# Block placement of the chunk-inverse products (levels X, N, NT): row half, column half and PSUM bank per head, with the copies that read them

A Trainium2 kernel in raw Bass, reviewed for correctness before it was run.

## The reference

~~~python
import jax, jax.numpy as jnp
from jax import lax
import numpy as np
D_MODEL = 1024
BATCH = 1
SEQ = 512
DEPTH = 1
C_CONV = 512
CONV_WIDTH = 31
RW_HEADS = 8
RW_HEAD_DIM = 64
RW_WIDTH = RW_HEADS * RW_HEAD_DIM
LORA_W = 32
LORA_A = 32
LORA_G = 96
N_BRANCH = 2
PK_HEADS = 8
PK_DIM = 256
PK_HALF = PK_DIM // 2
N_KEYS = 128
N_EXPERTS = N_KEYS * N_KEYS
PK_TOPK = 16
EXPERT_BLOCK = 128
NORM_EPS = 1e-6
LN_EPS = 1e-5
GN_EPS = 64e-5
COL_CONV = 2 * C_CONV
COL_RKV = 3 * RW_WIDTH
COL_LORA = LORA_W + LORA_A + LORA_G
COL_GATE = N_BRANCH * D_MODEL
D_IN = COL_CONV + COL_RKV + COL_LORA + COL_GATE
kernel_name = 'hybrid_conv_rwkv7_peer_block'
def rmsnorm(x, g):
    xf = x.astype(jnp.float32)
    y = xf * lax.rsqrt(jnp.mean(xf * xf, axis=-1, keepdims=True) + NORM_EPS)
    return (y * g.astype(jnp.float32)).astype(x.dtype)
def token_shift_lerp(z, mu):
    prev = jnp.pad(z, ((0, 0), (1, 0), (0, 0)))[:, :-1]
    return z + (prev - z) * mu
def conv_branch(u, dw, dw_b, ln_g, ln_b, pw, pw_b):
    a, b = jnp.split(u, 2, axis=-1)
    glu = a * jax.nn.sigmoid(b)
    y = lax.conv_general_dilated(
        glu, dw.reshape(CONV_WIDTH, 1, C_CONV).astype(glu.dtype),
        window_strides=(1,), padding=[(CONV_WIDTH - 1, 0)],
        dimension_numbers=('NWC', 'WIO', 'NWC'),
        feature_group_count=C_CONV) + dw_b
    yf = y.astype(jnp.float32)
    mean = jnp.mean(yf, axis=-1, keepdims=True)
    var = jnp.mean(jnp.square(yf - mean), axis=-1, keepdims=True)
    yn = (yf - mean) * lax.rsqrt(var + LN_EPS) * ln_g.astype(jnp.float32) + ln_b.astype(jnp.float32)
    yn = jax.nn.silu(yn).astype(u.dtype)
    return yn @ pw + pw_b
def rwkv7_branch(u, mu, w0, w2, a0, a2, g2, k_k, k_a, r_k, gn_g, gn_b, w_o):
    bsz, s = u.shape[0], u.shape[1]
    u = token_shift_lerp(u, mu)
    r, k, v, lw, la, lg = jnp.split(
        u, [RW_WIDTH, 2 * RW_WIDTH, 3 * RW_WIDTH,
            3 * RW_WIDTH + LORA_W, 3 * RW_WIDTH + LORA_W + LORA_A], axis=-1)
    w = -jax.nn.softplus(-(w0 + jnp.tanh(lw) @ w2)) - 0.5
    decay = jnp.exp(-jnp.exp(w.astype(jnp.float32)))
    a = jax.nn.sigmoid(a0 + la @ a2)
    g = jax.nn.sigmoid(lg) @ g2
    kk = k * k_k
    k = k * (1 + (a - 1) * k_a)
    def heads(t):
        return t.reshape(bsz, s, RW_HEADS, RW_HEAD_DIM).astype(jnp.float32)
    r_h, k_h, v_h, a_h, w_h, kk_h = map(heads, (r, k, v, a, decay, kk))
    kk_h = kk_h / jnp.maximum(jnp.linalg.norm(kk_h, axis=-1, keepdims=True), 1e-12)
    def step(state, inp):
        r_t, w_t, k_t, v_t, kk_t, a_t = inp
        sa = jnp.einsum('bhvk,bhk->bhv', state, -kk_t)
        state = (state * w_t[:, :, None, :]
                 + sa[..., None] * (kk_t * a_t)[:, :, None, :]
                 + v_t[..., None] * k_t[:, :, None, :])
        return state, jnp.einsum('bhvk,bhk->bhv', state, r_t)
    def time_major(t):
        return jnp.moveaxis(t, 1, 0)
    s0 = jnp.zeros((bsz, RW_HEADS, RW_HEAD_DIM, RW_HEAD_DIM), jnp.float32)
    _, y = lax.scan(step, s0, (time_major(r_h), time_major(w_h), time_major(k_h),
                               time_major(v_h), time_major(kk_h), time_major(a_h)))
    y = jnp.moveaxis(y, 0, 1)
    mean = jnp.mean(y, axis=-1, keepdims=True)
    var = jnp.mean(jnp.square(y - mean), axis=-1, keepdims=True)
    yn = ((y - mean) * lax.rsqrt(var + GN_EPS)
          * gn_g.reshape(RW_HEADS, RW_HEAD_DIM).astype(jnp.float32)
          + gn_b.reshape(RW_HEADS, RW_HEAD_DIM).astype(jnp.float32))
    bonus = jnp.sum(r_h * k_h * r_k.astype(jnp.float32), axis=-1, keepdims=True) * v_h
    o = (yn + bonus).reshape(bsz, s, RW_WIDTH).astype(u.dtype) * g
    return o @ w_o
def peer_ffn(h, w_q, keys, u_tab, v_tab):
    bsz, s, d = h.shape
    q = (h @ w_q).reshape(bsz, s, PK_HEADS, PK_DIM).astype(jnp.float32)
    kf = keys.astype(jnp.float32)
    s1 = jnp.einsum('bshd,hnd->bshn', q[..., :PK_HALF], kf[:, 0])
    s2 = jnp.einsum('bshd,hnd->bshn', q[..., PK_HALF:], kf[:, 1])
    v1, i1 = lax.top_k(s1, PK_TOPK)
    v2, i2 = lax.top_k(s2, PK_TOPK)
    cand = (v1[..., :, None] + v2[..., None, :]).reshape(bsz, s, PK_HEADS, PK_TOPK * PK_TOPK)
    best, c = lax.top_k(cand, PK_TOPK)
    e1 = jnp.take_along_axis(i1, c // PK_TOPK, axis=-1)
    e2 = jnp.take_along_axis(i2, c % PK_TOPK, axis=-1)
    expert = e1 * N_KEYS + e2
    gate = jax.nn.softmax(best, axis=-1)
    n_tok = bsz * s
    nb = n_tok // EXPERT_BLOCK
    hk = PK_HEADS * PK_TOPK
    xb = h.reshape(nb, EXPERT_BLOCK, d)
    eb = expert.reshape(nb, EXPERT_BLOCK, hk)
    gb = gate.reshape(nb, EXPERT_BLOCK, hk).astype(h.dtype)
    def block(args):
        xt, et, gt = args
        u_sel = jnp.take(u_tab, et, axis=0)
        act = jax.nn.gelu(jnp.einsum('tkd,td->tk', u_sel, xt), approximate=False)
        v_sel = jnp.take(v_tab, et, axis=0)
        return jnp.einsum('tk,tkd->td', gt * act, v_sel)
    out = lax.map(block, (xb, eb, gb))
    return out.reshape(bsz, s, d)
def setup_inputs(seed: int = 0) -> dict:
    key = jax.random.key(seed)
    ks = jax.random.split(key, 40)
    f32 = jnp.float32
    L = DEPTH
    def nrm(k, shape, std):
        return jax.random.normal(k, shape, f32) * std
    def ones_noise(k, shape, base=1.0):
        return base + 0.05 * jax.random.normal(k, shape, f32)
    return {
        'x': jax.random.normal(ks[0], (BATCH, SEQ, D_MODEL), f32),
        'norm_mix_g': ones_noise(ks[1], (L, D_MODEL)),
        'w_in': nrm(ks[2], (L, D_MODEL, D_IN), D_MODEL ** -0.5),
        'conv_dw': nrm(ks[3], (L, CONV_WIDTH, C_CONV), CONV_WIDTH ** -0.5),
        'conv_dw_b': nrm(ks[4], (L, C_CONV), 0.02),
        'conv_ln_g': ones_noise(ks[5], (L, C_CONV)),
        'conv_ln_b': nrm(ks[6], (L, C_CONV), 0.02),
        'conv_pw': nrm(ks[7], (L, C_CONV, D_MODEL), C_CONV ** -0.5),
        'conv_pw_b': nrm(ks[8], (L, D_MODEL), 0.02),
        'rw_mu': jax.random.uniform(ks[9], (L, COL_RKV + COL_LORA), f32),
        'rw_w0': jax.random.uniform(ks[10], (L, RW_WIDTH), f32, -5.0, -1.0),
        'rw_w2': nrm(ks[11], (L, LORA_W, RW_WIDTH), 0.3 * LORA_W ** -0.5),
        'rw_a0': nrm(ks[12], (L, RW_WIDTH), 0.1),
        'rw_a2': nrm(ks[13], (L, LORA_A, RW_WIDTH), LORA_A ** -0.5),
        'rw_g2': nrm(ks[14], (L, LORA_G, RW_WIDTH), LORA_G ** -0.5),
        'rw_k_k': ones_noise(ks[15], (L, RW_WIDTH), 0.85),
        'rw_k_a': ones_noise(ks[16], (L, RW_WIDTH)),
        'rw_r_k': nrm(ks[17], (L, RW_HEADS, RW_HEAD_DIM), 0.1),
        'rw_gn_g': ones_noise(ks[18], (L, RW_WIDTH)),
        'rw_gn_b': nrm(ks[19], (L, RW_WIDTH), 0.02),
        'rw_w_o': nrm(ks[20], (L, RW_WIDTH, D_MODEL), RW_WIDTH ** -0.5),
        'w_out': nrm(ks[21], (L, D_MODEL, D_MODEL), D_MODEL ** -0.5),
        'norm_ffn_g': ones_noise(ks[22], (L, D_MODEL)),
        'peer_wq': nrm(ks[23], (L, D_MODEL, PK_HEADS * PK_DIM), D_MODEL ** -0.5),
        'peer_keys': nrm(ks[24], (L, PK_HEADS, 2, N_KEYS, PK_HALF), PK_HALF ** -0.5),
        'peer_u': nrm(ks[25], (L, N_EXPERTS, D_MODEL), D_MODEL ** -0.5),
        'peer_v': nrm(ks[26], (L, N_EXPERTS, D_MODEL), 0.25),
        'norm_f_g': ones_noise(ks[27], (D_MODEL,)),
    }
def reference(x, norm_mix_g, w_in, conv_dw, conv_dw_b, conv_ln_g, conv_ln_b, conv_pw, conv_pw_b,
              rw_mu, rw_w0, rw_w2, rw_a0, rw_a2, rw_g2, rw_k_k, rw_k_a, rw_r_k, rw_gn_g, rw_gn_b,
              rw_w_o, w_out, norm_ffn_g, peer_wq, peer_keys, peer_u, peer_v, norm_f_g):
    for l in range(DEPTH):
        h = rmsnorm(x, norm_mix_g[l])
        proj = h @ w_in[l]
        u_conv, u_rw, gate_logits = jnp.split(
            proj, [COL_CONV, COL_CONV + COL_RKV + COL_LORA], axis=-1)
        y_conv = conv_branch(u_conv, conv_dw[l], conv_dw_b[l], conv_ln_g[l], conv_ln_b[l],
                             conv_pw[l], conv_pw_b[l])
        y_rw = rwkv7_branch(u_rw, rw_mu[l], rw_w0[l], rw_w2[l], rw_a0[l], rw_a2[l], rw_g2[l],
                            rw_k_k[l], rw_k_a[l], rw_r_k[l], rw_gn_g[l], rw_gn_b[l], rw_w_o[l])
        g_conv, g_rw = jnp.split(jax.nn.sigmoid(gate_logits), 2, axis=-1)
        x = x + (g_conv * y_conv + g_rw * y_rw) @ w_out[l]
        h = rmsnorm(x, norm_ffn_g[l])
        x = x + peer_ffn(h, peer_wq[l], peer_keys[l], peer_u[l], peer_v[l])
    return rmsnorm(x, norm_f_g)
_drawn_inputs = setup_inputs
def setup_inputs(seed=0):
    import zlib
    import numpy as np
    out = dict(_drawn_inputs(seed))
    spreads = {}
    factors = {'conv_dw_b': 3.136,
     'conv_ln_b': 4.842,
     'conv_pw_b': 3.677,
     'rw_w2': 5.589,
     'rw_a0': 3.529,
     'rw_k_k': 12.095,
     'rw_gn_g': 3.119,
     'rw_gn_b': 15.329,
     'conv_ln_g': 3.101,
     'norm_ffn_g': 3.207}
    for name, (base, spread) in spreads.items():
        noise = np.random.default_rng([zlib.crc32(name.encode()), seed]).standard_normal(out[name].shape)
        drawn = base * np.exp(spread * noise) if base else spread * noise
        out[name] = __import__('jax').numpy.asarray(drawn.astype(out[name].dtype))
    for name, factor in factors.items():
        out[name] = (out[name] * factor).astype(out[name].dtype)
    return out
~~~

## The kernel before

This version passed the check below.

Parts that the change does not touch are left out, as marked.

~~~python
from contextlib import ExitStack
import numpy as np
import concourse.bass as bass
from concourse import mybir
F32 = mybir.dt.float32
F32R = mybir.dt.float32r
U32 = mybir.dt.uint32
ALU = mybir.AluOpType
ACT = mybir.ActivationFunctionType
AX = mybir.AxisListType
P = 128
D, T = 1024, 512
DC = D // P
CB = 512 // P
TAPS = 31
HEADS, HD = 8, 64
CHUNK = 64
TT = T // P
LW, LA, LG = 32, 32, 96
PKH, TOPK, NK = 8, 16, 128
NORM_EPS, LN_EPS, GN_EPS = 1e-6, 1e-5, 64e-5
C_ID, C_M1024, C_M512, C_HEAD1, C_CENTER, C_IOTA = range(6)
NCONST = 6
S_STRICT, S_INCL, S_E1, S_E1TI, S_E2, S_E4, S_E8, S_E16, S_E32, S_ID = range(10)
NSMALL = 10
VEC = [("gmix", DC), ("dw", CB * TAPS), ("dwb", CB), ("lng", CB), ("lnb", CB), ("pwb", DC), ("mu", 12),
       ("mua", 1), ("mub", 1), ("w0", CB), ("a0", CB), ("kk", CB), ("ka", CB), ("rk", CB), ("gng", CB),
       ("gnb", CB), ("gffn", DC), ("eps", 3)]
VOFF = {}
# ... lines 30 to 33 left out
NVEC = _o
W_CONV, W_GATE, W_P, W_OUT, W_Q = 12, 20, 36, 44, 52
NW = 68
WRAW, WSPL = 4, 2
KRV = "krv"
DECAY = float(np.exp(-0.5))
G = 4
PRE = 2
NG = NK // G
DT = TT - 1
TD = DT * P
T_W = 32
NTB = TD // T_W
WI = TD // (2 * T_W)
NPRE = PRE * NG
PRE_W = 4 * WI
PRE_T = NPRE - PRE_W
SR = 8
RING = (191, 195, 199, 203, 149, 153, 169, 173)
POOL_V = ()
POOL_HOT = 2
KB = 1024
def build(nc, xT, consts, smalls, sels, reset, vecs, wlora, wall, w2a2, g2, keysT, uT, u_tab, v_tab, gfrow,
# ... lines 57 to 182 left out
    ssq = at("ssq", 186.5, [P, TT])
    rtok = at("rtok", 11.5, [P, TT])
    rsf = at("rsf", 186.5625, [P, TT])
    gfb = at("gfb", 36, [P, D])
    yo = at("yo", 12, [P, TT, D])
    sqj = at("sqj", 28, [P, D])
    def C(i):
        return cst[:, i, :]
    def vc(name, i=0, n=1, rows=P):
        o = VOFF[name] + i
        return vec[0:rows, o:o + n]
    def bc1(a, n):
        return a.unsqueeze(2).broadcast_to([P, a.shape[1], n, a.shape[2]])
    def bc2(a, n):
        return a.unsqueeze(3).broadcast_to([P, a.shape[1], a.shape[2], n])
    def bc(col, n):
        return col.unsqueeze(2).broadcast_to([P, col.shape[1], n])
    def small(i):
        return sml[:, i, :].unsqueeze(1).unsqueeze(1).broadcast_to([P, 2, CB, HD])
    def heads(a):
        return a.rearrange("p (q c) n -> p q c n", q=2)
    def by_chunk(a, t):
        return a[:, :, t * P:(t + 1) * P].rearrange("p c (q n) -> p q c n", n=CHUNK)
    def half(q):
        return slice(HD * q, HD * q + HD)
    def tile(t):
        return slice(t * P, (t + 1) * P)
    with ExitStack() as ctx:
        def sem(name):
            return ctx.enter_context(nc.semaphore(name))
        units = [ctx.enter_context(nc.psum_tensor(f"unit{i}", [P, 2, 512], F32)) for i in range(4)]
        bank = [units[i // 2][:, i % 2, :] for i in range(8)]
        filled = [sem(f"bank{i}_filled") for i in range(8)]
        taken = [sem(f"bank{i}_taken") for i in range(8)]
        turn = {}
        fills, takes = [0] * 8, [0] * 8
        s_cst, s_lora, s_small, s_keys = (sem(n) for n in
                                          ["cst_loaded", "lora_loaded", "small_loaded", "keys_loaded"])
        s_x = [sem(f"x{i}_loaded") for i in range(2)]
        sum_grown = sem("sum_grown")
        w_loaded = [sem(f"w{i}_loaded") for i in range(WRAW)]
        wh_ready, wl_ready = sem("wh_ready"), sem("wl_ready")
        wloh_ready, wlol_ready = sem("wloh_ready"), sem("wlol_ready")
        dve_order, pool_order = sem("dve_order"), sem("pool_order")
        h_new, h_high, h_split = sem("h_new"), sem("h_high"), sem("h_split")
        sq_ready = sem("sq_ready")
        xg_high, xg_split = sem("xg_high"), sem("xg_split")
        zero_ready = sem("zero_ready")
        lerp_part, lora_part, lora_ready = (sem(n) for n in [
            "lerp_part", "lora_part", "lora_ready"])
        kk_squared, kk_root, knorm_ready = sem("kk_squared"), sem("kk_root"), sem("knorm_ready")
        cum_ready, exps_ready, affine_ready, rr_ready = (sem(n) for n in [
            "cum_ready", "exps_ready", "affine_ready", "rr_ready"])
        rk_ready, feats_ready, bonus_ready = (sem(n) for n in [
            "rk_ready", "feats_ready", "bonus_ready"])
# ... lines 238 to 266 left out
        def wait_low(eng, q, g):
            mine = [x for x in range(G) if (x in POOL_V) == (g in POOL_V)]
            eng.wait_ge(vl_pool if g in POOL_V else vl_dve, len(mine) * q + mine.index(g) + 1)
        def wait_filled(eng, name):
            eng.wait_ge(filled[turn[name][0]], turn[name][1])
# ... lines 272 to 277 left out
        def ps(name):
            return bank[turn[name][0]]
        def pu(name):
            return units[turn[name][0] // 2]
        @block.tensor
        def _(pe):
# ... lines 284 to 301 left out
            def units_free():
                for b in range(6):
                    if takes[b]:
                        pe.wait_ge(taken[b], takes[b])
            def mm(out, lhsT, rhs, start=True, stop=True):
                return pe.matmul(out, lhsT, rhs, start=start, stop=stop, skip_group_check=True)
            def mm3(out, lH, lL, rH, rL, first, last):
# ... lines 309 to 320 left out
            def mean_square(name, b, total, nth):
                o = begin(name, b)
                pe.wait_ge(sum_grown, (nth + 1) * DC)
                mm(o[:, :], C(C_M1024), total[:, :]).then_inc(filled[b], 1)
            def first_half(n):
                o = begin(f"w{n}", 6 + n % 2)
# ... lines 327 to 348 left out
            def key_norms():
                u = begin_unit("knorm")
                pe.wait_ge(kk_squared, CB)
                for t in range(TT):
                    for i in range(CB):
                        last = mm(u[:, 0, t * HEADS:(t + 1) * HEADS], sqk[:, i, tile(t)], sel[:, i, :],
                                  t == 0 and i == 0, t == TT - 1 and i == CB - 1)
                last.then_inc(fill_sem("knorm"), 1)
            def to_channels(o, col):
                for i in range(CB):
                    for q in range(2):
                        hd = q * CB + i
                        last = mm(o[half(q), i * P:(i + 1) * P], col[:, hd:hd + 1].broadcast_to([P, HD]), C(C_ID))
                return last
            def low_rank(t):
                u = begin_unit(f"zw{t}", f"za{t}")
                for i in range(CB):
                    cols = slice(i * P, (i + 1) * P)
                    last_w = mm(u[:, 0, cols], w2a2_s[0:LW, cols], lwa[0:LW, tile(t)])
                    last_a = mm(u[:, 1, cols], w2a2_s[LW:LW + LA, cols], lwa[LW:LW + LA, tile(t)])
                last_w.then_inc(fill_sem(f"zw{t}"), 1)
                last_a.then_inc(fill_sem(f"za{t}"), 1)
# ... lines 371 to 374 left out
            def products(t, which):
                f = {"n": nkt, "b": bh, "k": kh, "r": r_in[:, :, tile(t)]}
                names = ((("M", "n", "b"), ("MT", "b", "n")), (("ak", "k", "n"), ("rb", "b", "r")),
                         (("rq", "k", "r"),))[which]
                u = begin_unit(*[f"{name}{t}" for name, _, _ in names], *([f"rk{t}"] if which == 2 else []))
                pe.wait_ge(feats_ready, t + 1)
                for k, (name, l, r) in enumerate(names):
                    for i in range(CB):
                        cols = slice(256 * k + HD * i, 256 * k + HD * i + HD)
                        for q, p in ((0, 0), (1, 1), (0, 1), (1, 0)):
                            last = mm(u[half(p), q, cols], f[l][half(q), i, half(p)], f[r][half(q), i, half(p)])
                    last.then_inc(fill_sem(f"{name}{t}"), 1)
                if which == 2:
                    for k in range(2):
                        last = mm(u[:, k, 256:512], C(C_HEAD1), pk[:, 2 * k:2 * k + 2, :])
                    last.then_inc(fill_sem(f"rk{t}"), 1)
            def token_major(t):
                pe.wait_ge(feats_ready, t + 1)
                for parts in ((("nktT", nkt), ("vT", v_in[:, :, tile(t)])), (("beT", be), ("keT", ke))):
                    u = begin_unit(*[f"{name}{t}" for name, _ in parts])
                    for k, (name, src) in enumerate(parts):
                        for i in range(CB):
                            last = pe.transpose(u[:, k, i * P:(i + 1) * P], src[:, i, :], C(C_ID))
                        last.then_inc(fill_sem(f"{name}{t}"), 1)
            def by_head(o, l, r, n=HD):
                for hd in range(HEADS):
                    for p in range(2):
                        last = mm(o[half(p), hd * n:(hd + 1) * n], l[half(p), hd, :], r[half(p), hd, :])
                return last
            def masked_value(a, b):
                u = begin_unit(f"MV{a}", f"MV{b}")
                for k, t in enumerate((a, b)):
                    wait_taken(pe, f"vT{t}")
                    wait_taken(pe, f"ak{t}")
                    by_head(u[:, k, :], mak[t % 2], v_tok[t % 2]).then_inc(fill_sem(f"MV{t}"), 1)
            def level_x(lv, a, b):
                u = begin_unit(f"X{lv}_{a}", f"X{lv}_{b}")
                for k, t in enumerate((a, b)):
                    if lv:
                        wait_taken(pe, f"N{lv - 1}_{t}")
                    else:
                        wait_taken(pe, f"rk{t}")
                    by_head(u[:, k, :], lt[t % 2], nn[t % 2]).then_inc(fill_sem(f"X{lv}_{t}"), 1)
            def level_n(lv, a, b):
                if lv == 4:
                    u = begin_unit(f"NT4_{a}", f"NT4_{b}")
                    for k, t in enumerate((a, b)):
                        wait_taken(pe, f"X4_{t}")
                        wait_taken(pe, f"NT3_{t}")
                        by_head(u[:, k, :], xx[t % 2], nt[t % 2]).then_inc(fill_sem(f"NT4_{t}"), 1)
                    return
                for t in (a, b):
                    u = begin_unit(f"N{lv}_{t}", f"NT{lv}_{t}")
                    wait_taken(pe, f"X{lv}_{t}")
                    if lv:
                        wait_taken(pe, f"NT{lv - 1}_{t}")
                    by_head(u[:, 0, :], nt[t % 2], xx[t % 2]).then_inc(fill_sem(f"N{lv}_{t}"), 1)
                    by_head(u[:, 1, :], xx[t % 2], nt[t % 2]).then_inc(fill_sem(f"NT{lv}_{t}"), 1)
            def solved(t):
                u = begin_unit(f"WS{t}")
                wait_taken(pe, f"NT4_{t}")
                wait_taken(pe, f"nktT{t}")
                wait_taken(pe, f"MV{t}")
                for k in range(2):
                    for hd in range(4):
                        for p in range(2):
                            last = mm(u[half(p), k, hd * P:(hd + 1) * P], nt[t % 2][half(p), 4 * k + hd, :],
                                      nm[t % 2][half(p), 4 * k + hd, :])
                last.then_inc(fill_sem(f"WS{t}"), 1)
            def transfer(t):
                s = t % 2
                u = begin_unit(f"at{t}", f"rt{t}")
                wait_taken(pe, f"WS{t}")
                wait_taken(pe, f"beT{t}")
                wait_taken(pe, f"rb{t}")
                for i in range(CB):
                    for p, q in ((0, 0), (1, 1), (0, 1), (1, 0)):
                        hd = q * CB + i
                        last = mm(u[half(q), p, i * P:(i + 1) * P], ws[s][half(p), hd, 0:HD], bm[s][half(p), hd, :])
                last.then_inc(fill_sem(f"at{t}"), 2)
            def inputs(t):
                s = t % 2
                u = begin_unit(f"B{t}", f"Y{t}")
                wait_taken(pe, f"keT{t}")
                wait_taken(pe, f"rq{t}")
                for i in range(CB):
                    for n in range(4):
                        for p, q in ((0, 0), (1, 1), (0, 1), (1, 0)):
                            hd = q * CB + i
                            o = u[half(q), p, 256 * (n % 2) + i * HD:256 * (n % 2) + (i + 1) * HD]
                            l, r = ((ke_tok[s][half(p), hd, :], v_tok[s][half(p), hd, :]),
                                    (v_tok[s][half(p), hd, :], mrk[s][half(p), hd, :]),
                                    (bm[s][half(p), hd, 0:HD], ws[s][half(p), hd, HD:]),
                                    (ws[s][half(p), hd, HD:], bm[s][half(p), hd, HD:]))[n]
                            last = mm(o, l, r, i == 0 and n == 0, i == CB - 1 and n == 3)
                last.then_inc(fill_sem(f"B{t}"), 2)
            def state_of(c):
# ... lines 472 to 476 left out
            def chain(c):
# ... lines 478 to 481 left out
                for i in range(CB):
                    for q in range(2):
                        last = mm(u[half(q), 0, i * HD:(i + 1) * HD], trans[t % 2][half(q), p, i, :], s_[half(q), i, :])
                last.then_inc(fill_sem(f"CH{c}"), 1)
            def state_out(t):
                u = begin_unit(f"SR{t}")
                wait_taken(pe, f"rt{t}")
                for p in range(2):
# ... lines 490 to 492 left out
                    for i in range(CB):
                        for q in range(2):
                            o = i * P + p * CHUNK
                            last = mm(u[half(q), 0, o:o + CHUNK], s_[half(q), i, :],
                                      r_in[half(q), i, t * P + p * CHUNK:t * P + (p + 1) * CHUNK])
                last.then_inc(fill_sem(f"SR{t}"), 1)
            def centre(t):
                u = begin_unit(f"gc{t}")
                wait_taken(pe, f"SR{t}")
                mm(u[:, 0, :], C(C_CENTER), yt[:, :, tile(t)]).then_inc(fill_sem(f"gc{t}"), 1)
            def group_square(t):
                u = begin_unit(f"gv{t}")
# ... lines 505 to 558 left out
            masked_value(0, 1)
            def level(lv, n, a, b, beside=()):
                level_x(lv, a, b)
                first_half(n)
# ... lines 563 to 633 left out
            for d in range(DC):
                n = W_P + d
                pe.wait_ge(wl_ready, n + 1)
                for name, b, c0, xH, xL, ready, per in ((f"pw{d}", 2 * (d % 2), 0, cyH, cyL, cy_ready, 1),
                                                        (f"wo{d}", 2 * (d % 2) + 1, CB, oH, oL, o_ready, 0)):
                    o = begin(name, b)
                    for c in range(CB):
                        if d == 0:
                            pe.wait_ge(ready, c + 1 if per else TT)
                        last = mm3(o[:, :], wH[:, n % WSPL, c0 + c, :], wL[:, n % WSPL, c0 + c, :],
                                   xH[:, c, :], xL[:, c, :], c == 0, c == CB - 1)
# ... lines 645 to 753 left out
        def _(sp):
            for i in range(2):
                half = slice(i * DC // 2, (i + 1) * DC // 2)
                sp.dma_start(xin[:, half, :], xT[:, half, :]).then_inc(s_x[i], 16)
            sp.dma_start(cst[:, :, :], consts).then_inc(s_cst, 16)
            sp.dma_start(sml[:, :, :], smalls).then_inc(s_cst, 16)
# ... lines 760 to 784 left out
            def store_g(n, s):
                sp.wait_ge(gelu_ready, n + 3)
                dst = g_dram[n] if isinstance(n, int) else g_dram[bass.ds(n, 1)].rearrange("n p t -> p (n t)")
                sp.dma_start(dst, ge[:, s, :]).then_inc(g_stored[s], 16)
            wait_filled(sp, f"wo{DC - 1}")
            for j in range(4):
# ... lines 791 to 850 left out
        def _(act):
# ... lines 852 to 861 left out
            def split_h(n):
# ... lines 863 to 865 left out
                if n >= WSPL:
                    wait_filled(act, wjob(n - WSPL))
                fn(wH[:, n % WSPL, :, :], wraw[:, n % WRAW, :, :], ACT.Copy).then_inc(wh_ready, 1)
            for c in range(DC):
                if c % (DC // 2) == 0:
# ... lines 871 to 874 left out
            act.wait_ge(s_lora, 16)
            fn(wloH[:, :, :], wlo[:, :, :], ACT.Copy).then_inc(wloh_ready, 1)
            wait_filled(act, "ms1")
            act.wait_ge(s_cst, 80)
# ... lines 879 to 881 left out
            for c in range(DC):
                act.wait_ge(h_new, c + 1)
                fn(hH[:, c, :], h[:, c, :], ACT.Copy).then_inc(h_high, 1)
            act.wait_ge(zero_ready, 1)
            for name, dst, n, col in (("lora_a", lwa, LW + LA, 12), ("lora_b", lgs, LG, 13)):
                wait_filled(act, name)
                fn(dst[0:n, :], ps(name)[0:n, :], ACT.Copy, scale=omu[0:n, col:col + 1]).then_inc(lora_part, 1)
            wait_taken(act, "lora_a")
            fn(lwa[0:LW, :], lwa[0:LW, :], ACT.Tanh).then_inc(lora_ready, 1)
# ... lines 891 to 918 left out
            for n in range(W_CONV):
                wait_filled(act, f"w{n}")
                dst = {"k": k_in, "r": r_in, "v": v_in}[KRV[n // CB]]
                fn(dst[:, n % CB, :], ps(f"w{n}")[:, :], ACT.Copy, scale=omu[:, n:n + 1]).then_inc(lerp_part, 1)
                split_h(n + 2)
                if n == 3:
# ... lines 925 to 940 left out
                    k = n - W_GATE
                    if k >= 2:
                        act.wait_ge(gate_stored[k % 2], 16 * (k // 2))
                    fn(gst[:, k % 2, :], ps(f"w{n}")[:, :], ACT.Sigmoid).then_inc(take_sem(f"w{n}"), 1)
                elif n % 2 == 0:
                    if n > W_CONV:
                        wait_taken(act, f"w{n - 1}")
                    fn(sgb[:, :], ps(f"w{n}")[:, :], ACT.Sigmoid).then_inc(take_sem(f"w{n}"), 1)
                split_h(n + 2)
            def token_copies(t):
                s = t % 2
                for k, (name, dst) in enumerate((("nktT", nm[s][:, :, 0:HD]), ("vT", v_tok[s][:, :, :]),
                                                 ("beT", bm[s][:, :, 0:HD]), ("keT", ke_tok[s][:, :, :]))):
                    wait_filled(act, f"{name}{t}")
                    fn(heads(dst), pu(f"{name}{t}")[:, k % 2, :].rearrange("p (c q n) -> p q c n", q=2, n=HD),
                       ACT.Copy).then_inc(take_sem(f"{name}{t}"), 1)
            def value_copies(a, b):
                for k, t in enumerate((a, b)):
                    wait_filled(act, f"MV{t}")
                    fn(nm[t % 2][:, :, HD:], pu(f"MV{t}")[:, k, :].rearrange("p (c n) -> p c n", n=HD),
                       ACT.Copy).then_inc(take_sem(f"MV{t}"), 1)
            def inverse_copies(lv, a, b):
                for i, t in enumerate((a, b)):
                    for k, (name, dst) in enumerate((("N", nn), ("NT", nt))):
                        if lv == 4 and name == "N":
                            continue
                        wait_filled(act, f"{name}{lv}_{t}")
                        fn(dst[t % 2][:, :, :].rearrange("p a b -> p (a b)"),
                           pu(f"{name}{lv}_{t}")[:, i if lv == 4 else k, :], ACT.Copy).then_inc(
                               take_sem(f"{name}{lv}_{t}"), 1)
            def solved_copy(t):
                wait_filled(act, f"WS{t}")
                fn(ws[t % 2][:, :, :].rearrange("p a b -> p (a b)"), pu(f"WS{t}")[:, :, :].rearrange("p a b -> p (a b)"),
                   ACT.Copy).then_inc(take_sem(f"WS{t}"), 1)
            def input_copies(t):
                wait_filled(act, f"Y{t}")
                fn(bst[t % 2][:, :, :, :].rearrange("p a b c -> p a (b c)"), pu(f"B{t}")[:, :, 0:256],
                   ACT.Copy).then_inc(take_sem(f"B{t}"), 1)
                wait_taken(act, f"rk{t}")
                fn(by_chunk(yt, t), pu(f"Y{t}")[:, :, 256:].rearrange("p q (c n) -> p q c n", n=CHUNK),
                   ACT.Copy).then_inc(take_sem(f"Y{t}"), 1)
            def bonus_shift(t):
                wait_taken(act, f"rk{t}")
                for i in range(CB):
                    last = fn(bonus[:, i, tile(t)], bonus[:, i, tile(t)], ACT.Identity, bias=vc("gnb", i))
                last.then_inc(bonus_ready, 1)
            def centred(t):
                wait_filled(act, f"gc{t}")
                if t:
                    wait_filled(act, f"gv{t - 1}")
                src = pu(f"gc{t}")[:, 0, :].rearrange("p (c n) -> p c n", n=P)
                fn(gsq[:, :, :], src, ACT.Square).then_inc(ysq_ready, 1)
                fn(yt[:, :, tile(t)], src, ACT.Copy).then_inc(take_sem(f"gc{t}"), 1)
            def group_root(t):
                wait_filled(act, f"gv{t}")
                fn(gdev[:, t, :], pu(f"gv{t}")[:, 0, 0:HEADS], ACT.Sqrt, bias=vc("eps", 2), scale=1.0 / HD).then_inc(
                    take_sem(f"gv{t}"), 1)
            def o_split(t):
                wait_taken(act, f"gg{t}")
                fn(oH[:, :, tile(t)], yt[:, :, tile(t)], ACT.Copy).then_inc(o_high, 1)
            decay_and_a(1)
            r_scaled(1)
# ... lines 1003 to 1067 left out
            wait_filled(act, "cvar")
            fn(cdev[:, :], pu("cvar")[:, 0, 0:TT], ACT.Sqrt, bias=vc("eps", 1)).then_inc(take_sem("cvar"), 1)
            group_root(2)
            centred(3)
# ... lines 1072 to 1082 left out
            for i in range(CB):
                act.wait_ge(cy_swish, i + 1)
                fn(cyH[:, i, :], cy[:, i, :], ACT.Copy).then_inc(cy_high, 1)
            o_split(3)
            after_fill(34)
            after_fill(35)
            for d in range(DC):
                wait_filled(act, f"wo{d}")
                split_h(W_P + d + 2)
                act.wait_ge(mixed, d + 1)
                fn(mixH[:, d, :], mm_[:, d % 2, :], ACT.Copy).then_inc(mix_high, 1)
            for d in range(DC):
                wait_filled(act, f"wout{d}")
                split_h(W_OUT + d + 2)
                wait_taken(act, f"wout{d}")
                fn(xgH[:, d, :], x1[:, d, :], ACT.Copy, scale=vc("gffn", d)).then_inc(xg_high, 1)
                if d >= 2:
                    act.wait_ge(sum_grown, DC + d - 1)
                fn(sq2[:, d % 2, :], x1[:, d, :], ACT.Square).then_inc(sq_ready, 1)
            fn(identr[:, :], C(C_ID), ACT.Copy).then_inc(ident_ready, 1)
            for m in range(2 * PKH):
                wait_filled(act, f"q{m}")
                if m >= 2:
                    wait_filled(act, f"sc{m - 2}")
                fn(qt[:, m % 2, :], ps(f"q{m}")[:, :], ACT.Copy).then_inc(take_sem(f"q{m}"), 1)
                split_h(W_Q + m + 2)
                if m == 0:
                    wait_filled(act, "ms2")
                    root(rs2[:, :], "ms2", 0).then_inc(take_sem("ms2"), 1)
                elif 2 <= m < DC + 2:
                    act.wait_ge(h_new, DC + m - 1)
                    fn(h2H[:, m - 2, :], h2f[:, m - 2, :], ACT.Copy).then_inc(h_high, 1)
                if m == 2 * PKH - 2:
                    act.wait_ge(wl_ready, NW)
                    act.wait_ge(u_loaded[0], 16)
                    fn(uH[:, 0, :, :], uraw[:, 0, :, :], ACT.Copy).then_inc(uh_ready, 1)
            wait_filled(act, "rt")
            fn(rtok[:, :], ps("rt")[:, 0:TT], ACT.Copy).then_inc(take_sem("rt"), 1)
            for name, dst in (("ht", h2T), ("xs", accs)):
                for k in range(2):
                    wait_filled(act, f"{name}{k}")
                    fn(dst[:, k * 512:(k + 1) * 512], ps(f"{name}{k}")[:, :], ACT.Copy).then_inc(
                        take_sem(f"{name}{k}"), 1)
            def u_high(n, lap, slot):
                act.wait_ge(u_loaded[slot], 16 * lap + 16)
                if not (isinstance(n, int) and n < 2):
                    act.wait_ge(scores_done, n - 1)
                fn(uH[:, slot % 2, :, :], uraw[:, slot, :, :], ACT.Copy).then_inc(uh_ready, 1)
            def gelu(n, s):
                act.wait_ge(scores_done, n + 1)
# ... lines 1133 to 1150 left out
            def across_copy(j, name):
                wait_filled(act, name)
                fn(et[:, j, :], ps(name)[:, 0:TD], ACT.Copy).then_inc(take_sem(name), 1)
            last = PRE_T // 4 - 1
            before_gelu(last, 0)
# ... lines 1156 to 1170 left out
            def w_batches(i, j):
                for b in range(4):
                    act.wait_ge(wmm_done, 4 + 16 * i + 4 * j + b + 1)
                    o = 4 * (4 * (j % 2) + b)
                    fn(wst[:, j // 2, :, o:o + 4].rearrange("p e t -> p t e"),
                       bank[6 + b % 2][:, :].rearrange("p (t e) -> p t e", t=4), ACT.Copy).then_inc(wst_ready, 1)
            def beside_w(i, first):
                for j in range(4):
# ... lines 1179 to 1188 left out
            def a_high(q, g):
                act.wait_ge(act_ready, G * q + g + 1 + G)
                act.wait_ge(unit_done, G * q + g + 1)
                fn(aH[:, g, :], af[:, g % 2, :], ACT.Copy).then_inc(ah_ready, 1)
            def v_high(q, g):
                act.wait_ge(v_loaded[g], 16 * q + 16)
                act.wait_ge(unit_done, G * q + g + 1)
                fn(vH[:, g, :], vraw[:, g, :], ACT.Copy).then_inc(vh_ready, 1)
            def own_gelu(q, s):
                act.wait_ge(act_ready, G * q + s + 3)
# ... lines 1199 to 1239 left out
        def _(dve):
# ... lines 1241 to 1245 left out
            def after(mark=None):
                dve.wait_ge(dve_order, mark or count[0])
            tt, tsc, stt = dve.tensor_tensor, dve.tensor_scalar, dve.scalar_tensor_tensor
            def split_l(n):
# ... lines 1250 to 1279 left out
            split_l(1)
            def lerp(name, dst, n, mu, part, nth, done):
                dve.wait_ge(part, nth)
                stt(dst[:, 1:], ps(name)[0:n, 0:T - 1], mu, dst[:, 1:], ALU.mult, ALU.add).then_inc(done, 1)
            lerp("lora_a", lwa[0:LW + LA, :], LW + LA, vc("mua", 0, 1, LW + LA), lora_part, 1, take_sem("lora_a"))
            lerp("lora_b", lgs[0:LG, :], LG, vc("mub", 0, 1, LG), lora_part, 2, take_sem("lora_b"))
# ... lines 1286 to 1294 left out
            def key_unit(t):
                dve.wait_ge(affine_ready, t + 1)
                wait_filled(dve, f"knb{t}")
                stt(flat(kn[:, :, :]), flat(kn[:, :, :]), -1.0, pu(f"knb{t}")[:, 0, :], ALU.mult, ALU.mult).then_inc(
                    take_sem(f"knb{t}"), 1)
            def features_b(t):
# ... lines 1301 to 1325 left out
            for n in range(W_CONV):
# ... lines 1327 to 1329 left out
                if n == 4:
                    wait_filled(dve, "knorm")
                    tsc(flat(knorm[:, :, :]), pu("knorm")[:, 0, 0:TT * HEADS], 1e-24, None, ALU.max).then_inc(
                        take_sem("knorm"), 1)
                elif n == 5:
# ... lines 1335 to 1345 left out
            def taps(k):
                for i, j in tap_order[done_taps[0]:done_taps[0] + k]:
                    done_taps[0] += 1
                    if j == 0:
                        wait_taken(dve, f"w{W_CONV + 2 * i + 1}")
                        ins = tsc(cy[:, i, :], glu[:, i, 0:T], vc("dw", i * TAPS), vc("dwb", i), ALU.mult, ALU.add)
                    else:
                        after(last_tap[i])
                        ins = stt(cy[:, i, :], glu[:, i, j:j + T], vc("dw", i * TAPS + j), cy[:, i, :],
                                  ALU.mult, ALU.add)
                    if j < TAPS - 1:
                        last_tap[i] = tick(ins)
                    else:
                        ins.then_inc(conv_out, 1)
            def after_fill(n):
# ... lines 1361 to 1365 left out
                split_l(n + 2)
            def part(name, k):
                return pu(name)[:, :, 256 * k:256 * k + 256].rearrange("p q (c n) -> p q c n", n=HD)
            def masks(t, which):
                s = t % 2
                if which == 0:
                    wait_filled(dve, f"MT{t}")
                    tt(heads(nn[s][:, :, :]), part(f"M{t}", 0), small(S_E1), ALU.mult).then_inc(take_sem(f"M{t}"), 1)
                    tt(heads(lt[s][:, :, :]), part(f"MT{t}", 1), small(S_STRICT), ALU.mult).then_inc(
                        take_sem(f"MT{t}"), 1)
                    wait_taken(dve, f"M{t}")
                    tick(tt(heads(nn[s][:, :, :]), heads(nn[s][:, :, :]), small(S_ID), ALU.add))
                    wait_taken(dve, f"MT{t}")
                    tick(tt(heads(lt[s][:, :, :]), heads(lt[s][:, :, :]), small(S_ID), ALU.add))
                    after()
                    tick(tt(heads(nt[s][:, :, :]), heads(lt[s][:, :, :]), small(S_E1TI), ALU.mult))
                elif which == 1:
                    wait_filled(dve, f"rb{t}")
                    for k, (name, dst, m) in enumerate((("ak", mak[s][:, :, :], S_STRICT),
                                                        ("rb", bm[s][:, :, HD:], S_INCL))):
                        tt(heads(dst), part(f"{name}{t}", k), small(m), ALU.mult).then_inc(take_sem(f"{name}{t}"), 1)
                else:
                    wait_filled(dve, f"rk{t}")
                    tt(heads(mrk[s][:, :, :]), part(f"rq{t}", 0), small(S_INCL), ALU.mult).then_inc(
                        take_sem(f"rq{t}"), 1)
                    tt(bonus[:, :, tile(t)].rearrange("p (q c) n -> p q c n", q=2),
                       pu(f"rk{t}")[:, :, 256:].rearrange("p q (c n) -> p q c n", n=P),
                       v_in[:, :, tile(t)].rearrange("p (q c) n -> p q c n", q=2), ALU.mult).then_inc(
                           take_sem(f"rk{t}"), 1)
            def level(lv, a, b):
                for k, t in enumerate((a, b)):
                    name = f"X{lv}_{t}"
                    wait_filled(dve, name)
                    tt(heads(xx[t % 2][:, :, :]), pu(name)[:, k, :].rearrange("p (q c n) -> p q c n", q=2, n=HD),
                       small((S_E2, S_E4, S_E8, S_E16, S_E32)[lv]), ALU.mult).then_inc(take_sem(name), 1)
            def ends_diagonal(t):
                wait_filled(dve, f"NT4_{t}")
                return tick(tt(trans[t % 2][:, :, :, :], small(S_ID),
                               pend[:, t].rearrange("p c q -> p q c").unsqueeze(3).broadcast_to([P, 2, CB, HD]),
                               ALU.mult))
            def transfers(t, mark):
                src = pu(f"at{t}")[:, :, :].rearrange("p q (c n) -> p q c n", n=P)
                wait_filled(dve, f"rt{t}")
                after(mark)
                tt(trans[t % 2][:, :, :, :], src[:, :, :, 0:HD], trans[t % 2][:, :, :, :], ALU.add).then_inc(
                    take_sem(f"at{t}"), 1)
                tt(by_chunk(r_in, t), src[:, :, :, HD:], by_chunk(r_in, t), ALU.add).then_inc(take_sem(f"rt{t}"), 1)
            def chained(c):
                t, p = c // 2, c % 2
                wait_filled(dve, f"CH{c}")
                wait_taken(dve, f"B{t}")
                if c >= 4:
                    wait_filled(dve, f"SR{(c - 3) // 2}")
                tt(flat(state[(c + 1) % 4][:, :, :]), pu(f"CH{c}")[:, 0, 0:256], flat(bst[t % 2][:, p, :, :]),
                   ALU.add).then_inc(take_sem(f"CH{c}"), 1)
            def state_added(t):
                wait_filled(dve, f"SR{t}")
                wait_taken(dve, f"Y{t}")
                if t:
                    dst, src = yt[:, :, tile(t)], pu(f"SR{t}")[:, 0, :].rearrange("p (c n) -> p c n", n=P)
                else:
                    dst = yt[:, :, CHUNK:P]
                    src = pu(f"SR{t}")[:, 0, :].rearrange("p (c n) -> p c n", n=P)[:, :, CHUNK:]
                tt(dst, src, dst, ALU.add).then_inc(take_sem(f"SR{t}"), 1)
            def group_inverse(t):
                wait_taken(dve, f"gv{t}")
                dve.reciprocal(gdev[:, t, :], gdev[:, t, :]).then_inc(gdev_ready, 1)
            def group_out(t):
                wait_taken(dve, f"gc{t}")
                wait_filled(dve, f"gr{t}")
                for i in range(CB):
                    ins = stt(yt[:, i, tile(t)], yt[:, i, tile(t)], vc("gng", i), pu(f"gr{t}")[:, 0, i * P:(i + 1) * P],
                              ALU.mult, ALU.mult)
                ins.then_inc(take_sem(f"gr{t}"), 1)
# ... lines 1440 to 1443 left out
                wait_filled(dve, f"gg{t}")
                tt(yt[:, :, tile(t)], yt[:, :, tile(t)], pu(f"gg{t}")[:, 1, :].rearrange("p (c n) -> p c n", n=P),
                   ALU.mult).then_inc(take_sem(f"gg{t}"), 1)
            def o_low(t):
# ... lines 1448 to 1602 left out
            for m in range(2 * PKH):
# ... lines 1604 to 1607 left out
                S = [ps(f"sc{m}")[:, t * P:(t + 1) * P] for t in range(TT)]
# ... lines 1609 to 1697 left out
            def weigh(i, par, g):
                q = 2 * i + par
                if g == 0:
                    dve.wait_ge(wg_loaded[par], 32 * i + (32 if par else 64))
                if g >= PRE:
                    dve.wait_ge(gelu_ready, NPRE + 2 * q + g - PRE + 3)
# ... lines 1704 to 1889 left out
def kernel(x, norm_mix_g, w_in, conv_dw, conv_dw_b, conv_ln_g, conv_ln_b, conv_pw, conv_pw_b,
# ... lines 1891 to 1942 left out
    for name, a in arrays.items():
        arrays[name] = a = np.ascontiguousarray(a)
        args[name] = nc.dram_tensor(name, a.shape, mybir.dt.from_np(a.dtype), kind="ExternalInput").ap()
    args["w_dram"] = nc.dram_tensor("w_dram", (NTB, P, NK, T_W), F32, kind="Internal").ap()
    args["g_dram"] = nc.dram_tensor("g_dram", (NPRE, P, TD), F32, kind="Internal").ap()
    args["gate_dram"] = nc.dram_tensor("gate_dram", (2 * DC, P, T), F32, kind="Internal").ap()
    args["y"] = nc.dram_tensor("y", (TT, P, D), F32, kind="ExternalOutput").ap()
# ... lines 1950 to 1953 left out
~~~

## The change

The inverse levels multiply sixteen 64x64 blocks per token tile. So far each block used only the diagonal quarters of the PE array, rows of half p into columns of half p. The change lets half of the heads come out in the other partition half, so that all four 64x64 quarters of the array have work in turn. Where heads are flipped, each row half writes its own PSUM bank. Tables (`LAID_X`, `LAID_N`, `LAID_NT`) record for every head and chunk where a block is read, where it lands and in which slot. The PSUM copies, the X masks and `solved` follow those tables.

~~~diff
--- before.py
+++ after.py
@@ -206,8 +206,29 @@
     def half(q):
         return slice(HD * q, HD * q + HD)
     def tile(t):
         return slice(t * P, (t + 1) * P)
+    def turned(lv, hd):
+        return 0 if lv in (0, 5) else (hd >> (lv + 1) % 2) & 1
+    def laid(frm, to):
+        flips = [frm(hd) ^ to(hd) for hd in range(HEADS)]
+        out = {}
+        for hd in range(HEADS):
+            for p in range(2):
+                i = p ^ frm(hd)
+                k = flips[:hd].count(flips[hd])
+                out[hd, p] = (i, p ^ to(hd), 4 * i + k if any(flips) else hd)
+        return out
+    LAID_X = [laid(lambda hd: 0, lambda hd, lv=lv: turned(lv, hd)) for lv in range(5)]
+    LAID_N = [laid(lambda hd, lv=lv: turned(lv, hd), lambda hd: 0) for lv in range(4)]
+    LAID_NT = [laid(lambda hd, lv=lv: turned(lv, hd), lambda hd, lv=lv: turned(lv + 1, hd)) for lv in range(5)]
+    PLAIN = laid(lambda hd: 0, lambda hd: 0)
+    def in_turn(to):
+        stay = [hp for hp in to if to[hp][0] == to[hp][1]]
+        cross = [hp for hp in to if to[hp][0] != to[hp][1]]
+        if not cross:
+            return stay
+        return [hp for k in range(0, len(stay), 2) for hp in (*stay[k:k + 2], *cross[k:k + 2])]
     with ExitStack() as ctx:
         def sem(name):
             return ctx.enter_context(nc.semaphore(name))
         units = [ctx.enter_context(nc.psum_tensor(f"unit{i}", [P, 2, 512], F32)) for i in range(4)]
@@ -406,40 +427,55 @@
                 for k, t in enumerate((a, b)):
                     wait_taken(pe, f"vT{t}")
                     wait_taken(pe, f"ak{t}")
                     by_head(u[:, k, :], mak[t % 2], v_tok[t % 2]).then_inc(fill_sem(f"MV{t}"), 1)
+            def blocks_of(u, k, hp, to, l, l_at, r, r_at):
+                i, o, s = to[hp]
+                assert l_at[hp][1] == r_at[hp][1] == i
+                cols = slice(256 * k + HD * (s % 4), 256 * k + HD * (s % 4) + HD)
+                return mm(u[half(o), s // 4, cols], l[half(i), l_at[hp][2], :], r[half(i), r_at[hp][2], :])
             def level_x(lv, a, b):
                 u = begin_unit(f"X{lv}_{a}", f"X{lv}_{b}")
+                to = LAID_X[lv]
                 for k, t in enumerate((a, b)):
                     if lv:
                         wait_taken(pe, f"N{lv - 1}_{t}")
                     else:
                         wait_taken(pe, f"rk{t}")
-                    by_head(u[:, k, :], lt[t % 2], nn[t % 2]).then_inc(fill_sem(f"X{lv}_{t}"), 1)
+                    for hp in in_turn(to):
+                        last = blocks_of(u, k, hp, to, lt[t % 2], PLAIN, nn[t % 2], LAID_N[lv - 1] if lv else PLAIN)
+                last.then_inc(fill_sem(f"X{lv}_{a}"), 2)
             def level_n(lv, a, b):
+                x_at, nt_at = LAID_X[lv], LAID_NT[lv - 1] if lv else PLAIN
                 if lv == 4:
                     u = begin_unit(f"NT4_{a}", f"NT4_{b}")
                     for k, t in enumerate((a, b)):
                         wait_taken(pe, f"X4_{t}")
                         wait_taken(pe, f"NT3_{t}")
-                        by_head(u[:, k, :], xx[t % 2], nt[t % 2]).then_inc(fill_sem(f"NT4_{t}"), 1)
+                        for hp in in_turn(LAID_NT[4]):
+                            last = blocks_of(u, k, hp, LAID_NT[4], xx[t % 2], x_at, nt[t % 2], nt_at)
+                    last.then_inc(fill_sem(f"NT4_{a}"), 2)
                     return
                 for t in (a, b):
                     u = begin_unit(f"N{lv}_{t}", f"NT{lv}_{t}")
                     wait_taken(pe, f"X{lv}_{t}")
                     if lv:
                         wait_taken(pe, f"NT{lv - 1}_{t}")
-                    by_head(u[:, 0, :], nt[t % 2], xx[t % 2]).then_inc(fill_sem(f"N{lv}_{t}"), 1)
-                    by_head(u[:, 1, :], xx[t % 2], nt[t % 2]).then_inc(fill_sem(f"NT{lv}_{t}"), 1)
+                    for hp in in_turn(LAID_N[lv]):
+                        blocks_of(u, 0, hp, LAID_N[lv], nt[t % 2], nt_at, xx[t % 2], x_at)
+                    for hp in in_turn(LAID_NT[lv]):
+                        last = blocks_of(u, 1, hp, LAID_NT[lv], xx[t % 2], x_at, nt[t % 2], nt_at)
+                    last.then_inc(fill_sem(f"N{lv}_{t}"), 2)
             def solved(t):
                 u = begin_unit(f"WS{t}")
                 wait_taken(pe, f"NT4_{t}")
                 wait_taken(pe, f"nktT{t}")
                 wait_taken(pe, f"MV{t}")
                 for k in range(2):
                     for hd in range(4):
                         for p in range(2):
-                            last = mm(u[half(p), k, hd * P:(hd + 1) * P], nt[t % 2][half(p), 4 * k + hd, :],
+                            last = mm(u[half(p), k, hd * P:(hd + 1) * P],
+                                      nt[t % 2][half(p), LAID_NT[4][4 * k + hd, p][2], :],
                                       nm[t % 2][half(p), 4 * k + hd, :])
                 last.then_inc(fill_sem(f"WS{t}"), 1)
             def transfer(t):
                 s = t % 2
@@ -964,10 +1000,11 @@
                     for k, (name, dst) in enumerate((("N", nn), ("NT", nt))):
                         if lv == 4 and name == "N":
                             continue
                         wait_filled(act, f"{name}{lv}_{t}")
-                        fn(dst[t % 2][:, :, :].rearrange("p a b -> p (a b)"),
-                           pu(f"{name}{lv}_{t}")[:, i if lv == 4 else k, :], ACT.Copy).then_inc(
+                        cols = 256 * (i if lv == 4 else k)
+                        fn(dst[t % 2][:, :, :].rearrange("p (q c) n -> p q (c n)", q=2),
+                           pu(f"{name}{lv}_{t}")[:, :, cols:cols + 256], ACT.Copy).then_inc(
                                take_sem(f"{name}{lv}_{t}"), 1)
             def solved_copy(t):
                 wait_filled(act, f"WS{t}")
                 fn(ws[t % 2][:, :, :].rearrange("p a b -> p (a b)"), pu(f"WS{t}")[:, :, :].rearrange("p a b -> p (a b)"),
@@ -1395,9 +1432,9 @@
             def level(lv, a, b):
                 for k, t in enumerate((a, b)):
                     name = f"X{lv}_{t}"
                     wait_filled(dve, name)
-                    tt(heads(xx[t % 2][:, :, :]), pu(name)[:, k, :].rearrange("p (q c n) -> p q c n", q=2, n=HD),
+                    tt(heads(xx[t % 2][:, :, :]), part(name, k),
                        small((S_E2, S_E4, S_E8, S_E16, S_E32)[lv]), ALU.mult).then_inc(take_sem(name), 1)
             def ends_diagonal(t):
                 wait_filled(dve, f"NT4_{t}")
                 return tick(tt(trans[t % 2][:, :, :, :], small(S_ID),
~~~

## The check

The check is the build for the chip, then a run in the instruction-level simulator with its race detector on. The run must end, and the outputs must be finite and agree with the reference within bounds. The ways it can end:

A. it passes
B. a data race: two accesses to the same memory (SBUF, PSUM or DRAM) that nothing orders, a PSUM bank conflict among them
C. a semaphore race: a wait that different increments can meet, or an increment or clear that is not ordered with a wait and can change what the wait sees
D. deadlock or hang: instructions wait on each other for ever, whether the build finds the cycle, the simulator stops, or the run times out
E. NaN or inf turns up in an output or on the way
F. wrong values: finite, but they differ from the reference by more than the check allows
G. a read of memory that was never written or still holds another tile's data, or an access out of bounds
H. the build refuses the kernel: no space, an operand or instruction that the hardware rules do not allow, or a check of the builder such as low-precision accumulation
I. the chip stops the program with an error

## The review, before the run

**Layout tables.** `hd >> (lv + 1) % 2` parses as `hd >> ((lv + 1) % 2)`. Levels 1 and 3 therefore turn odd heads, levels 2 and 4 turn heads with bit 1 set, and levels 0 and 5 turn none. Flips are 0 or four heads for X and N. For NT the XOR pattern 0,1,1,0,0,1,1,0 at levels 1 to 3 also gives four, as do levels 0 and 4. So with four flips `k` stays in 0..3 and `4 * i + k` stays in 0..7; with none the slot is `hd`.

Two blocks collide only if i, o and k all agree. Equal i and o imply equal flip, and then k differs between heads. The sixteen blocks therefore fill two banks x four slots x two halves exactly, with no hole to read unwritten. `in_turn` emits eight stay and eight cross blocks where heads are flipped, and sixteen stay blocks otherwise, so all sixteen.

**Operand halves.** X reads `lt` at PLAIN (half p) and `nn` at `LAID_N[lv-1]`, whose output half is p. N and NT contract at p ^ turned(lv). `LAID_X[lv]` and `LAID_NT[lv-1]` both end at that half. `blocks_of` asserts this. `LAID_NT[4]` ends at turned(5) = 0, so `solved` correctly reads `half(p)` and takes only the slot from the table.

**PSUM to SBUF.** A block sits in bank s//4 at column 256*k + 64*(s%4). `inverse_copies` reads `[:, :, cols:cols + 256]` into `"p (q c) n -> p q (c n)"`, so slot 4q+c is s. N has k=0, NT has k=1, and level 4 uses the tile index; all match the writer. DVE's `part(name, k)` is the same view, and `part` is defined before `level`. The first `nn`, `lt` and `nt` come from `masks` in head order, which is PLAIN.

**Masks.** `small(...)` broadcasts over heads only and varies by partition. A turned X block needs both partition halves of `smalls` to be alike. Its construction is not shown, but both halves hold equivalent 64-step chunks, so one 64x64 mask repeated is what the old code needed too.

**Fill counts.** Each tile's block group now spans both banks, so a consumer must not start on one result while PE writes the other. X, N/NT and NT4 now signal once with 2 after the last matmul. The two names of a unit share one semaphore, as `transfer` and `inputs` already rely on (`fill_sem(f"at{t}"), 2`). Waits for v+1 and v+2 both pass. Take counts are unchanged, one per name. X is read only by DVE and N/NT only by ACT, so no two reading engines meet in a unit.

**Deadlock.** X_a now also needs `N{lv-1}_b` (or `rk_b`) taken, and NT4_a needs X4_b and NT3_b taken. ACT takes a and b in one `inverse_copies` call. DVE takes X_a and X_b in one `level` call. `rk_b` had to precede DVE's `level(0)` already, since X0_b needed it. `ends_diagonal` must already follow `level(4)`. No new cycle forms.

**SBUF reuse.** `nn`, `nt` and `xx` are overwritten after fills that come no earlier than before, behind the same PE reads. The `wait_taken` lines before each product are kept.

**PE tiles and banks.** Cross quarters (rows 0 to columns 64 and back) are already used by `products`. The PSUM page of the Trainium skill reports a collision when different row tiles write one bank and quadrant together. With flips, bank equals row half, so that cannot occur. Plain levels write separate halves, as before. The one mixed place is `level_n(0)`: N head 7, p=0 writes rows 0 into bank 1 half 0, and NT head 1, p=1 writes rows 64 there five matmuls later. Two matmuls on row half 0 lie between them, so they do not overlap.

**Flags and numerics.** Every block is one start/stop matmul, so clearing written-bits loses no sum. The products and their values are unchanged.

**Least trusted:** the slot arithmetic through five levels, because an error there gives finite wrong values; it closes by hand. Next is the unseen body of `begin_unit`.

A 0.91, B 0.025, C 0.01, D 0.015, E 0.005, F 0.02, G 0.005, H 0.01, I 0.00

Forecast: A

## The result

The version failed with a data race.

~~~text
PsumBankConflict: PSUM bank conflict (core 0): PE WRITE(unit2) and the earlier PE WRITE(unit2) both use PSUM bank 4, partitions 64-95, and nothing orders them: the earlier instruction is PE instruction #737 and engine PE is only synchronized with PE instructions through #717. PSUM collision: two Tensor Engine matmuls from different row tiles (stationary operands at SBUF partitions 64 and 0, tiling mode 64x64) write the same PSUM bank quadrant (partitions 64-127 and 64-127) without ordering. The PE array runs different row tiles of one tiling mode concurrently; on trn2 this is NRT error 1004 (PSUM_COLLISION) at 4 or more fp32 columns per matmul and silently wrong sums at 1-2 columns. Order the two with a semaphore wait, or put them on different banks. (neuron-cc's scheduler fences such pairs, in a pass concourse does not run; Tile serializes the accesses to each PSUM bank.)
Prior Instruction I-1030 :  PE Matmult out=[dt.float32@unit2_set+65728:[[1024, 64], [1, 64]]] in=[dt.float32@xx0_104_set+32960:[[512, 64], [1, 64]], dt.float32@nt0_106_set+32960:[[512, 64], [1, 64]]] start_tensor_calc=True stop_tensor_calc=True tile_size=(64, 64) tile_position=(64, 64) 
Current Instruction I-1041 :  PE Matmult out=[dt.float32@unit2_set+65792:[[1024, 64], [1, 64]]] in=[dt.float32@nt0_106_set+64:[[512, 64], [1, 64]], dt.float32@xx0_104_set+64:[[512, 64], [1, 64]]] start_tensor_calc=True stop_tensor_calc=True tile_size=(64, 64) tile_position=(0, 64) 
~~~

## The repair

A later version passed the same check. Against the failing version:

~~~diff
--- before.py
+++ after.py
@@ -449,23 +449,35 @@
                 if lv == 4:
                     u = begin_unit(f"NT4_{a}", f"NT4_{b}")
                     for k, t in enumerate((a, b)):
                         wait_taken(pe, f"X4_{t}")
                         wait_taken(pe, f"NT3_{t}")
                         for hp in in_turn(LAID_NT[4]):
                             last = blocks_of(u, k, hp, LAID_NT[4], xx[t % 2], x_at, nt[t % 2], nt_at)
                     last.then_inc(fill_sem(f"NT4_{a}"), 2)
                     return
+                if lv == 0:
+                    u = begin_unit(f"N0_{a}", f"N0_{b}")
+                    for k, t in enumerate((a, b)):
+                        wait_taken(pe, f"X0_{t}")
+                        for hp in in_turn(LAID_N[0]):
+                            last = blocks_of(u, k, hp, LAID_N[0], nt[t % 2], PLAIN, xx[t % 2], x_at)
+                    last.then_inc(fill_sem(f"N0_{a}"), 2)
+                    u = begin_unit(f"NT0_{a}", f"NT0_{b}")
+                    for k, t in enumerate((a, b)):
+                        for hp in in_turn(LAID_NT[0]):
+                            last = blocks_of(u, k, hp, LAID_NT[0], xx[t % 2], x_at, nt[t % 2], PLAIN)
+                    last.then_inc(fill_sem(f"NT0_{a}"), 2)
+                    return
                 for t in (a, b):
                     u = begin_unit(f"N{lv}_{t}", f"NT{lv}_{t}")
                     wait_taken(pe, f"X{lv}_{t}")
-                    if lv:
-                        wait_taken(pe, f"NT{lv - 1}_{t}")
+                    wait_taken(pe, f"NT{lv - 1}_{t}")
                     for hp in in_turn(LAID_N[lv]):
                         blocks_of(u, 0, hp, LAID_N[lv], nt[t % 2], nt_at, xx[t % 2], x_at)
                     for hp in in_turn(LAID_NT[lv]):
                         last = blocks_of(u, 1, hp, LAID_NT[lv], xx[t % 2], x_at, nt[t % 2], nt_at)
                     last.then_inc(fill_sem(f"N{lv}_{t}"), 2)
             def solved(t):
                 u = begin_unit(f"WS{t}")
                 wait_taken(pe, f"NT4_{t}")
                 wait_taken(pe, f"nktT{t}")
@@ -995,19 +1007,19 @@
                     wait_filled(act, f"MV{t}")
                     fn(nm[t % 2][:, :, HD:], pu(f"MV{t}")[:, k, :].rearrange("p (c n) -> p c n", n=HD),
                        ACT.Copy).then_inc(take_sem(f"MV{t}"), 1)
             def inverse_copies(lv, a, b):
                 for i, t in enumerate((a, b)):
                     for k, (name, dst) in enumerate((("N", nn), ("NT", nt))):
                         if lv == 4 and name == "N":
                             continue
                         wait_filled(act, f"{name}{lv}_{t}")
-                        cols = 256 * (i if lv == 4 else k)
+                        cols = 256 * (i if lv in (0, 4) else k)
                         fn(dst[t % 2][:, :, :].rearrange("p (q c) n -> p q (c n)", q=2),
                            pu(f"{name}{lv}_{t}")[:, :, cols:cols + 256], ACT.Copy).then_inc(
                                take_sem(f"{name}{lv}_{t}"), 1)
             def solved_copy(t):
                 wait_filled(act, f"WS{t}")
                 fn(ws[t % 2][:, :, :].rearrange("p a b -> p (a b)"), pu(f"WS{t}")[:, :, :].rearrange("p a b -> p (a b)"),
                    ACT.Copy).then_inc(take_sem(f"WS{t}"), 1)
             def input_copies(t):
                 wait_filled(act, f"Y{t}")
~~~

## Which parts matter

Each of these was run through the same check:

- only the part of the repair at lines 458 to 458 (from `for t in (a, b):`) of the failing version: gave wrong values ("output 0 (1, 512, 1024): relative error 2.153e-02 (under 2e-2 is asked for); farthest at (0, 360, 493): 0.6773329973220825 for 0.46120744943618774")
- only the part of the repair at lines 1004 to 1004 (from `cols = 256 * (i if lv == 4 else k)`) of the failing version: failed with a data race, as before
- the repair without its part at lines 461 to 462 (from `if lv:`) of the failing version: passed the check
- the repair without its part at lines 1004 to 1004 (from `cols = 256 * (i if lv == 4 else k)`) of the failing version: gave wrong values ("output 0 (1, 512, 1024): relative error 2.153e-02 (under 2e-2 is asked for); farthest at (0, 360, 493): 0.6773329973220825 for 0.46120744943618774")

## Why

**The fault.** At level 0 `level_n` puts two layouts into one unit. `begin_unit(f"N{lv}_{t}", f"NT{lv}_{t}")` gives `N0` and `NT0` the same pair of banks, in different columns.

`LAID_N[0]` has no flips, because `turned(0, hd)` is 0 and its target side is the constant 0. `laid` then takes `4 * i + k if any(flips) else hd`, so the slot is the head. The bank `s // 4` goes by head, and block (hd, p) goes from row half p to output half p.

`LAID_NT[0]` flips the odd heads, because `turned(1, hd)` is `hd & 1`. Its slot is `4 * i + k`, so the bank goes by the row half i. An odd head goes from row half p to output half 1 - p.

So `N0` heads 0 to 3, p = 1, write bank 0 of the unit, partitions 64-127, from rows 64. The odd `NT0` heads, p = 0, write the same bank and partitions from rows 0. The mirror case is bank 1, partitions 0-63: `N0` heads 4 to 7, p = 0, against odd `NT0` heads, p = 1. No wait stands between the two loops.

**The message.** The row step is 1024, so partition 64 starts at 65536.

- The earlier write at 65728 is column 192, in bank 0 of unit2, which is bank 4. Its operands are `xx0` and `nt0` at slot 3 of partition 64, and its tile position is (64, 64). That is `N0`, head 3, p = 1.
- The current write at 65792 is column 256, so k = 1, slot 0, the same bank. Its operands are at slot 1 of partition 0, and its tile position is (0, 64). That is `NT0`, head 1, p = 0.

Sixteen N blocks come in head order, so (3, 1) is number 7 counted from 0. `in_turn(LAID_NT[0])` begins (0,0), (0,1), (1,0), so (1,0) is number 18. The gap is 11, as from I-1030 to I-1041. `NT0` (0,0) and (0,1) each meet only `N0` blocks of their own row half, so (1,0) is the first to clash.

Level 0 is certain. An N block with i = 1 in slot 3 exists only in the unflipped layout, since flipped layouts give i = 1 slots 4 to 7. At levels 1 to 3 both tables flip four heads, so bank equals row half in both products. At level 4 only `NT4` is written.

**The repair.** The inserted `if lv == 0:` block gives `N0_a` and `N0_b` one unit and `NT0_a` and `NT0_b` another. In the first, row half p writes only partition half p. In the second, each row half has its own bank. No bank quadrant then receives both row tiles from the products of one unit. This removes the sharing itself and does not merely silence the check.

`cols = 256 * (i if lv in (0, 4) else k)` has no part in the race: alone, it left the race as before. The new placement needs it, because k now stands for the tile at level 0. Without it ACT reads `N0_b` from tile a's columns and `NT0_a` from tile b's. That gave the wrong values, 2.153e-02 against 2e-2.

Making `wait_taken(pe, f"NT{lv - 1}_{t}")` unconditional changes nothing, since `lv` is at least 1 there. The repair without it passed.

**Not settled.** The body of `begin_unit` is left out, so which units the new calls take is not shown. Which even tile the message concerns is not fixed by the text. Keeping the shared unit with a wait between the loops was not run.

## On a chip

Harm is possible: by the Trainium skill's PSUM page, two TensorE writes from different row tiles of one tiling mode into one bank and quadrant raise error 1004 at four or more fp32 columns, and these write 64. Nothing shown settles whether matmuls this far apart (eleven in the reported pair, five in the closest) really overlap in time on silicon; the code shows no wait between them.

## The review in hindsight

The review found the right place and the right rule, then argued both away. The step that failed is "Two matmuls on row half 0 lie between them, so they do not overlap." It took spacing in the instruction stream for ordering. The check asks for a semaphore wait or different banks, and `level_n` has neither between its N loop and its NT loop at level 0.

It also worked out one pair only, N head 7, p = 0 against NT head 1, p = 1. Listing all writers of each bank and half would have shown two clashing groups. The pair that the tool named, N head 3, p = 1 against NT head 1, p = 0, belongs to the other group and comes one matmul sooner.

The sentence "With flips, bank equals row half, so that cannot occur" holds for a flipped table, and `LAID_N[0]` is the unflipped one that shares a unit with a flipped one. The cause was thus named, but B was given 0.025 and the least trust went to the slot arithmetic, which the passing repair keeps unchanged.

## What to carry to other kernels

When matmul blocks move between row halves and column halves of the PE array, list for each PSUM bank and quadrant every row tile that writes it, across all products that share the unit. Two layouts that are each safe alone can clash where one chooses the bank by head and the other by row half; look first at the level where only one of them is turned. Distance in program order does not count as ordering for this check, whose message asks for a semaphore wait or different banks. When products are moved to other banks, move the columns that the copies read with them, for here the wrong columns missed the bound only narrowly.
